# A change to a kernel

A Trainium2 kernel in Tile. Each change is traced through the code before it is run; then its result is given, and at the end why.

## The reference

~~~python
import jax, jax.numpy as jnp
from jax import lax
import numpy as np
D_MODEL = 1024
BATCH = 1
SEQ = 1024
DEPTH = 1
DEC_BATCH = 8
DEC_SEQ = 1
PAST_LEN = 8192
PAGE_SIZE = 128
EXPAND = 2
D_MIX = EXPAND * D_MODEL
W_A = D_MIX // 2
W_B = D_MIX - W_A
CONV_WIDTH = 31
B_HEADS = 8
B_HEAD_DIM = W_B // B_HEADS
CHUNK = 128
D_IN = 3 * W_A + 3 * W_B
EPS = 1e-6
kernel_name = "hybrid_conv_chunkgmlp_decode_step"
def _rmsnorm(x, g):
    xf = x.astype(jnp.float32)
    y = xf * lax.rsqrt(jnp.mean(xf * xf, axis=-1, keepdims=True) + EPS)
    return (y * g.astype(jnp.float32)).astype(x.dtype)
def _layernorm(x, g, b):
    xf = x.astype(jnp.float32)
    mu = jnp.mean(xf, axis=-1, keepdims=True)
    var = jnp.mean(jnp.square(xf - mu), axis=-1, keepdims=True)
    y = (xf - mu) * lax.rsqrt(var + EPS)
    return (y * g.astype(jnp.float32) + b.astype(jnp.float32)).astype(x.dtype)
def _depthwise_conv_valid(x_padded, w, b):
    c = x_padded.shape[-1]
    out = lax.conv_general_dilated(
        x_padded, w[:, None, :].astype(x_padded.dtype), window_strides=(1,), padding="VALID",
        dimension_numbers=("NWC", "WIO", "NWC"), feature_group_count=c)
    return out + b
def _spatial_gate(v, w_s, b_s):
    L = v.shape[2]
    mask = jnp.tril(jnp.ones((L, L), dtype=bool))
    ws = jnp.where(mask[None], w_s[:, :L, :L], jnp.zeros((), w_s.dtype))
    out = jnp.einsum("hts,ncshd->ncthd", ws, v)
    return out + jnp.transpose(b_s[:, :L])[None, None, :, :, None]
def _layer(x, conv_buf, chunk_len, norm_g, w_in, conv_w, conv_b, a_ln_g, a_ln_b,
           b_ln_g, b_ln_b, w_s, b_s, w_out):
    n, t, _ = x.shape
    h = _rmsnorm(x, norm_g)
    z = h @ w_in
    a_val, a_gl, a_gate, b_u, b_v, b_gate = jnp.split(
        z, [W_A, 2 * W_A, 3 * W_A, 3 * W_A + W_B, 3 * W_A + 2 * W_B], axis=-1)
    a_in = a_val * jax.nn.sigmoid(a_gl)
    a_seq = jnp.concatenate([conv_buf, a_in], axis=1)
    a_conv = _depthwise_conv_valid(a_seq, conv_w, conv_b)
    a_out = jax.nn.silu(_layernorm(a_conv, a_ln_g, a_ln_b)) * jax.nn.silu(a_gate)
    new_buf = a_seq[:, -(CONV_WIDTH - 1):]
    vn = _layernorm(b_v, b_ln_g, b_ln_b)
    vc = vn.reshape(n, t // chunk_len, chunk_len, B_HEADS, B_HEAD_DIM)
    gated = _spatial_gate(vc, w_s, b_s).reshape(n, t, W_B)
    b_out = b_u * gated * jax.nn.silu(b_gate)
    y = x + jnp.concatenate([a_out, b_out], axis=-1) @ w_out
    return y, new_buf, b_v[:, -chunk_len:]
def setup_inputs(seed: int = 0) -> dict:
    key = jax.random.key(seed)
    ks = jax.random.split(key, 16)
    f32 = jnp.float32
    x_prompt = jax.random.normal(ks[0], (BATCH, SEQ, D_MODEL), f32)
    x_sample = jax.random.normal(ks[1], (DEC_BATCH, DEC_SEQ, D_MODEL), f32)
    state_conv = 0.5 * jax.random.normal(ks[2], (DEPTH, DEC_BATCH, CONV_WIDTH - 1, W_A), f32)
    norm_g = 1.0 + 0.01 * jax.random.normal(ks[3], (DEPTH, D_MODEL), f32)
    w_in = jax.random.normal(ks[4], (DEPTH, D_MODEL, D_IN), f32) * D_MODEL ** -0.5
    conv_w = jax.random.normal(ks[5], (DEPTH, CONV_WIDTH, W_A), f32) * CONV_WIDTH ** -0.5
    conv_b = 0.01 * jax.random.normal(ks[6], (DEPTH, W_A), f32)
    a_ln_g = 1.0 + 0.01 * jax.random.normal(ks[7], (DEPTH, W_A), f32)
    a_ln_b = 0.01 * jax.random.normal(ks[8], (DEPTH, W_A), f32)
    b_ln_g = 1.0 + 0.01 * jax.random.normal(ks[9], (DEPTH, W_B), f32)
    b_ln_b = 0.01 * jax.random.normal(ks[10], (DEPTH, W_B), f32)
    w_s = jax.random.normal(ks[11], (DEPTH, B_HEADS, CHUNK, CHUNK), f32) * CHUNK ** -0.5
    b_s = 1.0 + 0.01 * jax.random.normal(ks[12], (DEPTH, B_HEADS, CHUNK), f32)
    w_out = jax.random.normal(ks[13], (DEPTH, D_MIX, D_MODEL), f32) * (0.5 * D_MIX ** -0.5)
    final_g = 1.0 + 0.01 * jax.random.normal(ks[14], (D_MODEL,), f32)
    return {"x_prompt": x_prompt, "x_sample": x_sample, "state_conv": state_conv,
            "norm_g": norm_g, "w_in": w_in, "conv_w": conv_w, "conv_b": conv_b,
            "a_ln_g": a_ln_g, "a_ln_b": a_ln_b, "b_ln_g": b_ln_g, "b_ln_b": b_ln_b,
            "w_s": w_s, "b_s": b_s, "w_out": w_out, "final_g": final_g}
def reference(x_prompt, x_sample, state_conv, norm_g, w_in, conv_w, conv_b, a_ln_g, a_ln_b,
              b_ln_g, b_ln_b, w_s, b_s, w_out, final_g):
    hp = x_prompt
    hs = x_sample
    conv_p, conv_s, v_p, v_s = [], [], [], []
    for l in range(DEPTH):
        params = (norm_g[l], w_in[l], conv_w[l], conv_b[l], a_ln_g[l], a_ln_b[l],
                  b_ln_g[l], b_ln_b[l], w_s[l], b_s[l], w_out[l])
        zero_buf = jnp.zeros((hp.shape[0], CONV_WIDTH - 1, W_A), hp.dtype)
        hp, cb_p, vr_p = _layer(hp, zero_buf, CHUNK, *params)
        hs, cb_s, vr_s = _layer(hs, state_conv[l].astype(hs.dtype), hs.shape[1], *params)
        conv_p.append(cb_p)
        conv_s.append(cb_s)
        v_p.append(vr_p)
        v_s.append(vr_s)
    y_prompt = _rmsnorm(hp, final_g)
    y_sample = _rmsnorm(hs, final_g)
    conv_state_prompt = jnp.stack(conv_p, axis=0)
    conv_state_sample = jnp.stack(conv_s, axis=0)
    chunk_v_prompt = jnp.stack(v_p, axis=0)
    chunk_v_sample = jnp.stack(v_s, axis=0)
    return (y_prompt, y_sample, conv_state_prompt, conv_state_sample, chunk_v_prompt, chunk_v_sample)
_first_inputs = setup_inputs
def setup_inputs(seed=0):
    import zlib
    import numpy as np
    out = dict(_first_inputs(seed))
    spreads = {}
    factors = {}
    for name, (base, spread) in spreads.items():
        noise = np.random.default_rng([zlib.crc32(name.encode()), seed]).standard_normal(out[name].shape)
        drawn = base * np.exp(spread * noise) if base else spread * noise
        out[name] = __import__('jax').numpy.asarray(drawn.astype(out[name].dtype))
    for name, factor in factors.items():
        out[name] = (out[name] * factor).astype(out[name].dtype)
    return out
_narrow_inputs = setup_inputs
def setup_inputs(seed=0):
    out = dict(_narrow_inputs(seed))
    wider = {'norm_g': 6.33,
     'conv_b': 12.0,
     'a_ln_g': 12.0,
     'a_ln_b': 12.0,
     'b_ln_g': 12.0,
     'b_ln_b': 12.0,
     'b_s': 12.0,
     'final_g': 6.44}
    for name, times in wider.items():
        mean = out[name].mean()
        out[name] = (mean + times * (out[name] - mean)).astype(out[name].dtype)
    return out
_drawn_inputs = setup_inputs
def setup_inputs(seed=0):
    import zlib
    import numpy as np
    out = dict(_drawn_inputs(seed))
    spreads = {}
    factors = {'a_ln_g': 3.144, 'a_ln_b': 3.979, 'b_ln_g': 3.311, 'b_ln_b': 3.472}
    for name, (base, spread) in spreads.items():
        noise = np.random.default_rng([zlib.crc32(name.encode()), seed]).standard_normal(out[name].shape)
        drawn = base * np.exp(spread * noise) if base else spread * noise
        out[name] = __import__('jax').numpy.asarray(drawn.astype(out[name].dtype))
    for name, factor in factors.items():
        out[name] = (out[name] * factor).astype(out[name].dtype)
    return out
~~~

## The kernel

This version passes the check below. Parts that the changes do not touch are left out, as marked.

~~~python
from collections import deque
from contextlib import ExitStack
import concourse.bass as bass
import concourse.tile as tile
from concourse import mybir
from concourse._compat import with_exitstack
from concourse.masks import make_identity
F32 = mybir.dt.float32
F32R = mybir.dt.float32r
AF = mybir.ActivationFunctionType
ALU = mybir.AluOpType
D = 1024
NP_ = 1024
NS = 8
NT = NP_ + NS
KT = 8
PW = 258
NG = 3
GWS = (384, 384, 264)
GO = (0, 384, 768)
WDS = ((128, 128, 128), (128, 128, 128), (128, 128, 8))
GS = tuple(slice(o, o + w) for o, w in zip(GO, GWS))
CW = 31
H = CW - 1
EPS = 1e-6
NF = 13
NU = 51
MMT = 0.12
KEEP_C = (4, 5, 6, 7)
RAW_C = (6, 7)
KEEP_G = (6, 7)
PRODS = (((1, 0), "nB11", "a"), ((1, 1), "nT3", "e"), ((2, 0), "T2", "b"), ((2, 1), "nB21", "a"),
         ((3, 0), "T1", "b"), ((3, 1), "nT4", "c"), ((4, 0), "nB22", "b"))
@with_exitstack
def body(ctx, tc, xT, w_in, w_out, state, stateT, conv_w, vecs, wsT, w00, b_s,
         yT, csT, cs_s, cv_p, cv_s):
    nc = tc.nc
    cpool = ctx.enter_context(tc.tile_pool(name="cpool", bufs=1))
    pool = ctx.enter_context(tc.tile_pool(name="pool", bufs=1))
    psp = ctx.enter_context(tc.tile_pool(name="psp", bufs=1, space=bass.MemoryType.PSUM))
    dpool = ctx.enter_context(tc.tile_pool(name="dpool", bufs=1, space=bass.MemoryType.DRAM))
    def U(shape, name, dt=F32):
        return pool.tile(shape, dt, tag="u", name=name, bufs=NU)
    def PS(tag, name):
        return psp.tile([128, 2, 512], F32, tag="p" + tag, name=name, bufs=1)
    def C(shape, name, dt=F32):
        return cpool.tile(shape, dt, name=name)
    def DR(shape, name):
        return dpool.tile(shape, F32, tag=name, name=name, bufs=1)
    V = nc.vector
    A = nc.scalar
    T = nc.tensor
    G = nc.gpsimd
    SP = nc.sync
    ident = C([128, 128], "ident")
    make_identity(nc, ident)
    ones_m = C([128, 128], "ones_m")
    G.memset(ones_m, 1.0 / D)
    nhalf = C([128, 16], "nhalf")
# ... lines 60 to 70 left out
    rs = C([128, 3, 9], "rs")
    CB, AG, AB, BG, BB, NGC, FG = range(7)
    est = {"pe": 0.0, "dve": 0.0}
    def dve(c):
        est["dve"] = max(est["dve"], est["pe"]) + c
    fill = deque()
    outq = deque()
    slotno = [0]
    opened = []
    def later(fn, wait=2):
        outq.append((slotno[0] + wait, fn))
    def pump(margin=1.0, pe_ok=False):
        while fill and est["dve"] < est["pe"] + margin:
            kind, cost, fn = fill[0]
            if kind == "bar":
                if not opened:
                    return
                fill.popleft()
                continue
            if kind == "delay":
                if fn is None and margin < 1e8:
                    fill[0] = (kind, cost, est["pe"] + cost)
                    return
                if margin < 1e8 and est["pe"] < fn:
                    return
                fill.popleft()
                continue
            if kind == "pe" and not pe_ok:
                return
            fill.popleft()
            fn()
            if kind == "pe":
                est["pe"] += cost
            else:
                dve(cost)
    def slot_end():
        slotno[0] += 1
        while outq and outq[0][0] <= slotno[0]:
            outq.popleft()[1]()
# ... lines 110 to 113 left out
    N_U = len(units)
    R, HL = {}, {}
# ... lines 116 to 121 left out
    SUMS = {"S1": ((3, 0), (4, 1), (3, 1)), "S3": ((1, 1), (1, 0), (4, 1)), "S2": ((2, 0), (1, 0), (3, 0)),
            "S4": ((4, 0), (2, 1), (2, 0))}
    def wsum(u, name):
        (oi, oh), (ai, ah), (bi, bh) = SUMS[name]
        V.tensor_tensor(out=R[u, oi][:, oh, :], in0=R[u, ai][:, ah, :], in1=R[u, bi][:, bh, :], op=ALU.add)
        dve(0.62)
    def whigh(u, i):
        if i == 4:
            t = U([128, 2, 512], f"HL{u}_4", F32R)
            h, l = t[:, 0:1, :], t[:, 1:2, :]
        else:
            h = U([128, 2, 512], f"H{u}_{i}", F32R)
            l = U([128, 2, 512], f"L{u}_{i}", F32R)
        HL[u, i] = (h, l)
        A.activation(h, R[u, i][:, 0:1, :] if i == 4 else R[u, i], AF.Copy)
    def wlow(u, i):
        h, l = HL[u, i]
        V.tensor_tensor(out=l, in0=R[u, i][:, 0:1, :] if i == 4 else R[u, i], in1=h, op=ALU.subtract)
        dve(0.62 if i == 4 else 1.15)
    def wsplit(u, i):
        whigh(u, i)
        wlow(u, i)
    X = {}
    F = {}
    xr = {}
    def load_x(p, q):
        X[p, q] = U([128, 2, 2, PW], f"x{p}_{q}")
        SP.dma_start(X[p, q].rearrange("p t a c -> p t (a c)"),
                     xT[256 * q:256 * q + 256, 2 * PW * p:2 * PW * (p + 1)].rearrange("(t p) s -> p t s", p=128))
    CN = PW // 3
    xsq = {}
    def square_x(p, q):
        sq = U([128, 2, 2, PW], f"xsq{p}_{q}")
        A.activation(sq, X[p, q], AF.Square)
        xsq[p, q] = sq
    def sum_x(p):
        for q in range(1, 4):
            V.tensor_tensor(out=xsq[p, 0], in0=xsq[p, 0], in1=xsq.pop((p, q)), op=ALU.add)
        dve(3.5)
    def sum_x_dma(p):
        for a, b in ((0, 1), (2, 3), (0, 2)):
            G.dma_start(xsq[p, a], xsq.pop((p, b)), accum_op=ALU.add)
    def stat_x(p, ps):
        sq = xsq.pop((p, 0))
        for c in range(6):
            for t in range(2):
                T.matmul(ps[:CN, 0, c:c + 1], lhsT=sq[:, t, c // 3, CN * (c % 3):CN * (c % 3) + CN], rhs=ones_m[:, :1],
                         start=t == 0, stop=t == 1)
    def rstd_x(p, ps):
        V.tensor_scalar(out=xrs[:CN, p, :6], in0=ps[:CN, 0, :6], scalar1=EPS, scalar2=None, op0=ALU.add)
        G.tensor_tensor(out=xrs[:CN, p, 6:], in0=xrs[:CN, p, :6], in1=nhalf[:CN, :6], op=ALU.pow)
    def bcast_x(p, ps):
        for c in range(6):
            T.matmul(ps[:, c // 3, CN * (c % 3):CN * (c % 3) + CN], lhsT=xrs[:CN, p, 6 + c:7 + c].to_broadcast([CN, 128]),
                     rhs=ident[:CN, :CN], start=True, stop=True)
        xr[p] = U([128, 2, PW], f"xr{p}")
        A.activation(xr[p], ps[:, :, :PW], AF.Copy)
    def warm(n):
        p = PS("e", f"warm{slotno[0]}_{n}")
        for _ in range(n):
            T.matmul(p[:, 0, :128], lhsT=ones_m, rhs=ident, start=True, stop=True)
    def scale_x(p, q):
        for t in range(2):
            V.scalar_tensor_tensor(out=X[p, q][:, t], in0=X[p, q][:, t],
                                   scalar=vec[:, NGC, 2 * q + t:2 * q + t + 1], in1=xr[p], op0=ALU.mult, op1=ALU.mult)
        dve(1.3)
    raw = {}
    NEG = {"nB11": (0, 0), "nB21": (1, 0), "nB22": (1, 1)}
    def xpre(p, name):
        h = U([128, 4, PW], f"h{name}_{p}", F32R)
        l = U([128, 4, PW], f"l{name}_{p}", F32R)
        F[name, p] = (h, l)
        if name in NEG:
            kh, a = NEG[name]
            for j in range(2):
                A.activation(h[:, 2 * j:2 * j + 2, :], X[p, 2 * kh + j][:, :, a, :], AF.Copy, scale=-1.0)
            return
        t = U([128, 4, PW], f"t{name}_{p}")
        for j in range(2):
            tj = t[:, 2 * j:2 * j + 2, :]
            B11, B12 = (X[p, j][:, :, a, :] for a in range(2))
            B21, B22 = (X[p, 2 + j][:, :, a, :] for a in range(2))
            x0, x1, op = {"nT3": lambda: (B12, B22, ALU.subtract),
                          "T2": lambda: (B11, raw["nT3"][:, 2 * j:2 * j + 2, :], ALU.subtract),
                          "T1": lambda: (B12, B11, ALU.subtract),
                          "nT4": lambda: (B21, raw["T2"][:, 2 * j:2 * j + 2, :], ALU.subtract)}[name]()
            V.tensor_tensor(out=tj, in0=x0, in1=x1, op=op)
        raw[name] = t
        A.activation(h, t, AF.Copy)
        dve(1.21)
    def xpost(p, name):
        h, l = F[name, p]
        if name in NEG:
            kh, a = NEG[name]
            for j in range(2):
                V.scalar_tensor_tensor(out=l[:, 2 * j:2 * j + 2, :], in0=X[p, 2 * kh + j][:, :, a, :], scalar=-1.0,
                                       in1=h[:, 2 * j:2 * j + 2, :], op0=ALU.mult, op1=ALU.subtract)
            dve(1.22)
            return
        V.tensor_tensor(out=l, in0=raw[name], in1=h, op=ALU.subtract)
        dve(1.15)
    Z = {}
    def prod(i, lanes, kts):
        (wi, wh), name, bank = PRODS[i]
        z = Z[bank]
        for kt in kts:
            cs = slice(kt * 128, kt * 128 + 128)
            for (we, xe) in ((0, 0), (0, 1), (1, 0)):
                for s, (u, p) in enumerate(lanes):
                    first = bank in "ae" and i < 2 and kt == 0 and we == 0 and xe == 0
                    T.matmul(z[:, s, :PW], lhsT=HL[u, wi][we][:, wh, cs], rhs=F[name, p][xe][:, kt, :],
                             start=first, stop=(kt == 3 and we == 1), skip_group_check=True)
                    est["pe"] += MMT
    row = {}
    def spots(lanes, tiles, z, lohi):
        def block(t, s):
            return t[:, s:s + NT].rearrange("q (a b c) -> q a b c", a=2, b=2)
# ... lines 239 to 243 left out
    FUNC = {"P": AF.Sigmoid, "v": AF.Copy, "B": AF.Silu, "G": AF.Silu}
# ... lines 245 to 253 left out
    def evac0(lanes, z, lohi):
        for sl, src, dst in spots(lanes, rows(lanes, 0), z, lohi):
            A.activation(dst, src, FUNC[units[lanes[0][0]][0]], scale=-1.0)
# ... lines 257 to 268 left out
    vsD = DR([8, D], "vsD")
    Ssum = [None]
    cc = {}
    lnc = {}
    def lnload(k):
        lnc[k] = U([128, NT], f"lc{k}")
        SP.dma_start(lnc[k], cD[k])
    def acc_item(k):
        def acc():
            c = cc.pop(k)
            if k in RAW_C:
                lnc[k] = c
            if k == 7:
                V.tensor_tensor(out=Ssum[0], in0=Ssum[0], in1=c, op=ALU.add)
                lnload(0)
                lnload(1)
                return
            if k == 0:
                Ssum[0] = U([128, NT], "ssum")
                G.dma_start(Ssum[0], c)
            else:
                G.dma_start(Ssum[0], c, accum_op=ALU.add)
            if k not in RAW_C:
                G.dma_start(cD[k], c)
        fill.append(("dve", 1.15 if k == 7 else 0.0, acc))
    def conv_items(k, ap):
        st = {}
        HN = NP_ // 2
        others = [0] + list(range(2 * NF + 1, CW))
        def start():
# ... lines 299 to 305 left out
            st["c"] = c
            st["m"] = [U([128, HN], f"m{k}"), c[:, :HN], c[:, HN:NP_]]
            for e in range(3):
                A.activation(st["m"][e], src(e, 0), AF.Copy, scale=wt(e, 0))
        fill.append(("dve", 1.25, start))
        def src(e, i):
            return ap[:, 2 + 2 * i:2 + 2 * i + NP_:2] if e == 0 else st["d"][:, e - 1, i:i + HN]
        def wt(e, i):
            return cws[:, k, i:i + 1] if e == 0 else cw[:, k, 2 * i + e:2 * i + e + 1]
        def taps(i, e):
            def f():
                V.scalar_tensor_tensor(out=st["m"][e], in0=src(e, i), scalar=wt(e, i), in1=st["m"][e],
                                       op0=ALU.mult, op1=ALU.add)
            return f
        def gtap(n):
            def f():
                j = others[n]
                p = U([128, NP_], f"prod{k}_{j}")
                pv = p.rearrange("q (e m) -> q e m", e=2)
                av = ap[:, j:j + NP_].rearrange("q (m e) -> q e m", e=2)
                if n == 0:
                    A.activation(pv, av, AF.Identity, scale=cw[:, k, j:j + 1], bias=vec[:, CB, k:k + 1])
                else:
                    A.activation(pv, av, AF.Copy, scale=cw[:, k, j:j + 1])
                if n == 0:
                    st["g"] = p
                else:
                    G.dma_start(st["g"], p, accum_op=ALU.add)
            return f
        n = 0
        for i in range(1, NF):
            while n < len(others) and (n * (NF - 3) < i * len(others) or k == 7 and n <= i):
                fill.append(("dve", 0.0, gtap(n)))
                n += 1
            for e in range(3):
                fill.append(("dve", 0.665, taps(i, e)))
            if i == 3 and k:
                acc_item(k - 1)
        def fin():
            c = cc[k] = st.pop("c")
            m = st.pop("m")
            V.scalar_tensor_tensor(out=c[:, NP_:], in0=ap[:, H + NP_:H + NT], scalar=cw[:, k, H:CW],
                                   in1=csmp[:, k, :], op0=ALU.mult, op1=ALU.add)
            for e in range(2):
                V.tensor_tensor(out=m[1 + e], in0=m[0], in1=m[1 + e], op=ALU.add)
            g = st.pop("g")
            if k < 7:
                G.dma_start(c[:, :NP_], g, accum_op=ALU.add)
            else:
                V.tensor_tensor(out=c[:, :NP_], in0=c[:, :NP_], in1=g, op=ALU.add)
        fill.append(("dve", 1.4 if k < 7 else 2.6, fin))
    ln = {}
    mixa = {}
    def ln_items():
        order = (7, 6, 0, 1, 2, 3, 4, 5)
        acc_item(7)
        def mean():
            ln["m"] = U([128, NT], "lnmean")
            p = PS("e", "lnm")
            for q in range(2):
                T.matmul(p[:, q, :], lhsT=ones_m, rhs=Ssum[0][:, 512 * q:512 * q + 512], start=True, stop=True)
            A.activation(ln["m"][:, :NP_].rearrange("p (a b) -> p a b", a=2), p, AF.Copy)
            p = PS("e", "lnms")
            T.matmul(p[:, 0, :NS], lhsT=ones_m, rhs=Ssum[0][:, NP_:], start=True, stop=True)
            A.activation(ln["m"][:, NP_:], p[:, 0, :NS], AF.Copy)
            ln["q"] = U([128, NT], "lnq")
            dve(2.0)
        fill.append(("delay", 1.0, None))
        fill.append(("pe", 2.0, mean))
        def cen(k):
            def f():
                c = lnc[k]
                if k < 4:
                    lnload(k + 2)
                V.tensor_tensor(out=c, in0=c, in1=ln["m"], op=ALU.subtract)
                if k == order[0]:
                    A.activation(ln["q"], c, AF.Square)
                else:
                    ln["s", k] = U([128, NT], f"lns{k}")
                    A.activation(ln["s", k], c, AF.Square)
                if k in KEEP_C:
                    mixa[k] = c
                else:
                    later(lambda: SP.dma_start(ccD[k], lnc.pop(k)), 2)
            return f
        def qacc(k):
            def f():
                V.tensor_tensor(out=ln["q"], in0=ln["q"], in1=ln.pop(("s", k)), op=ALU.add)
            return f
        for n, k in enumerate(order):
            fill.append(("dve", 1.15, cen(k)))
            if n >= 2:
                fill.append(("dve", 1.15, qacc(order[n - 1])))
        fill.append(("dve", 1.15, qacc(order[7])))
        def var():
            p = PS("e", "lnv")
            for c in range(9):
                n = 128 if c < 8 else NS
                T.matmul(p[:n, 0, c:c + 1], lhsT=ln["q"][:, 128 * c:128 * c + n], rhs=ones_m[:, :1],
                         start=True, stop=True)
            V.tensor_scalar(out=rs[:, 0, :8], in0=p[:, 0, :8], scalar1=EPS, scalar2=None, op0=ALU.add)
            V.tensor_scalar(out=rs[:NS, 0, 8:9], in0=p[:NS, 0, 8:9], scalar1=EPS, scalar2=None, op0=ALU.add)
            G.tensor_tensor(out=rs[:, 1, :8], in0=rs[:, 0, :8], in1=nhalf[:, :8], op=ALU.pow)
            G.tensor_tensor(out=rs[:NS, 1, 8:9], in0=rs[:NS, 0, 8:9], in1=nhalf[:NS, :1], op=ALU.pow)
            ln["v"] = True
        fill.append(("dve", 0.0, split_next))
        fill.append(("delay", 0.5, None))
        fill.append(("pe", 2.0, var))
        fill.append(("dve", 0.0, split_next))
        fill.append(("delay", 2.0, None))
        fill.append(("bar", 0.0, None))
        fill.append(("pe", 2.5, ln_bc))
        for k in range(10):
            if k < 8:
                fill.append(("dve", 1.15, lambda k=k: mixa_norm(k)))
            if 1 <= k < 9:
                fill.append(("dve", 1.3, lambda k=k - 1: mixa_gate(k)))
            if k >= 2:
                fill.append(("dve", 0.0, lambda k=k - 2: low_m(0, k)))
    def ln_bc():
        ln["r"] = U([128, NT], "lnr")
        p = PS("e", "lnb")
        for c in range(8):
            T.matmul(p[:, c // 4, 128 * (c % 4):128 * (c % 4) + 128], lhsT=rs[:, 1, c:c + 1].to_broadcast([128, 128]),
                     rhs=ident, start=True, stop=True)
        A.activation(ln["r"][:, :NP_].rearrange("p (a b) -> p a b", a=2), p, AF.Copy)
        p = PS("e", "lnbs")
        T.matmul(p[:, 0, :NS], lhsT=rs[:NS, 1, 8:9].to_broadcast([NS, 128]), rhs=ident[:NS, :NS], start=True, stop=True)
        A.activation(ln["r"][:, NP_:], p[:, 0, :NS], AF.Copy)
        for k in range(3):
            mixa_load(k)
    def mixa_load(k):
        while outq:
            slot_end()
        if k not in KEEP_C:
            mixa[k] = U([128, NT], f"ma{k}")
            SP.dma_start(mixa[k], ccD[k])
        if k not in KEEP_G:
            ln["g", k] = U([128, NT], f"sg{k}")
            SP.dma_start(ln["g", k], sgD[k])
    def mixa_norm(k):
        V.tensor_tensor(out=mixa[k], in0=mixa[k], in1=ln["r"], op=ALU.mult)
        A.activation(mixa[k], mixa[k], AF.Silu, scale=vec[:, AG, k:k + 1], bias=vec[:, AB, k:k + 1])
        if k < 5:
            mixa_load(k + 3)
    def mixa_gate(k):
        a, g = mixa.pop(k), ln.pop(("g", k))
        gv = g[:, :NP_].rearrange("q (m e) -> q m e", e=2)
        V.tensor_tensor(out=gv, in0=a[:, :NP_].rearrange("q (e m) -> q m e", e=2), in1=gv, op=ALU.mult)
        V.tensor_tensor(out=g[:, NP_:], in0=a[:, NP_:], in1=g[:, NP_:], op=ALU.mult)
        mixa[k] = g
        high_m(0, k)
    vs_ = {}
    def v_work(j, vts):
        va = [U([128, 4, 256], f"va{j}_{q}") for q in range(2)]
        if j == 0:
            vs_["t"] = U([NS, D], "vsm")
        def part(e):
            def f():
                p = PS("e", f"vp{j}_{e}").rearrange("p q (c d) -> p q c d", c=4)
                for c in range(8):
                    T.transpose(p[:, c // 4, c % 4, :], vts[e][:, 128 * c:128 * c + 128], ident)
                for q in range(2):
                    A.activation(va[q][:, :, 128 * e:128 * e + 128], p[:, q], AF.Copy)
                est["pe"] += 0.88
            return f
        def smp():
            p = PS("e", f"vps{j}")
            for e in range(2):
                T.transpose(p[:NS, 0, 128 * e:128 * e + 128], vts[e][:, NP_:], ident)
            A.activation(vs_["t"][:, 256 * j:256 * j + 256], p[:NS, 0, :256], AF.Copy)
            est["pe"] += 0.22
            for c in range(8):
                V.bn_stats(st6[:, c, j, :], va[c // 4][:, c % 4, :])
            dve(8 * 0.35)
            def st():
                SP.dma_start(cv_p[:, 256 * j:256 * j + 256], va[1][:, 3, :])
                for q in range(2):
                    SP.dma_start(vD[j][:, 4 * q:4 * q + 4].rearrange("p c e d -> p c (e d)"), va[q])
            later(st)
            if j == 3:
                v_aggr()
        return [part(0), part(1), smp]
    def v_aggr():
        later(lambda: SP.dma_start(cv_s, vs_["t"]), 0)
        for c in range(8):
            V.bn_aggr(mv[:, c, :], st6[:, c, :, :])
        for q in range(2):
            V.bn_stats(st6s[:, q, :], vs_["t"][:, 512 * q:512 * q + 512])
        V.bn_aggr(mv[:NS, 8, :], st6s)
        dve(4.0)
        for (n, a, b) in ((128, 0, 8), (NS, 8, 9)):
            V.tensor_scalar(out=rs[:n, 0, a:b], in0=mv[:n, a:b, 1], scalar1=EPS, scalar2=None, op0=ALU.add)
            G.tensor_tensor(out=rs[:n, 1, a:b], in0=rs[:n, 0, a:b], in1=nhalf[:n, :b - a], op=ALU.pow)
        for (n, a, b) in ((128, 0, 8), (NS, 8, 9)):
            V.scalar_tensor_tensor(out=rs[:n, 2, a:b], in0=mv[:n, a:b, 0], scalar=-1.0, in1=rs[:n, 1, a:b],
                                   op0=ALU.mult, op1=ALU.mult)
        vs_["n"] = U([NS, D], "vsn")
        A.activation(vs_["n"], vs_["t"], AF.Identity, scale=rs[:NS, 1, 8:9], bias=rs[:NS, 2, 8:9])
        later(lambda: SP.dma_start(vsD, vs_.pop("n")))
    vh, wc = {}, {}
    def v_load(h):
        if h < 8:
            j, e = divmod(h, 2)
            vh[h] = U([128, 8, 128], f"vh{h}")
            SP.dma_start(vh[h], vD[j][:, :, e, :])
            wc[h] = pool.tile([128, 3, 128], F32, tag="wc", name=f"wc{h}", bufs=2)
            SP.dma_start(wc[h][:, 0:2, :], wcD[:, h])
            SP.dma_start(wc[h][:NS, 2, :], vsD[:, 128 * h:128 * h + 128])
    def v_norm(h, cs):
        for c in cs:
            A.activation(vh[h][:, c, :], vh[h][:, c, :], AF.Identity, scale=rs[:, 1, c:c + 1],
                         bias=rs[:, 2, c:c + 1])
    t2 = {}
    def gate_work(h):
        t = U([128, NT], f"t2_{h}")
        t2[h] = t
        ps = {}
        def main():
            p = ps["m"] = PS("e", f"gp{h}")
            for c in range(8):
                T.matmul(p[:, c // 4, 128 * (c % 4):128 * (c % 4) + 128], lhsT=vh[h][:, c, :], rhs=wc[h][:, 0, :],
                         start=True, stop=True)
            est["pe"] += 1.8
        def main_v():
            V.scalar_tensor_tensor(
                out=t[:, :NP_].rearrange("p (c d) -> p c d", c=8),
                in0=ps["m"].rearrange("p q (c d) -> p (q c) d", c=4),
                scalar=vec[:, BG, h:h + 1], in1=wc[h][:, 1:2, :].to_broadcast([128, 8, 128]),
                op0=ALU.mult, op1=ALU.add)
            dve(1.2)
        def smp():
            p = ps["s"] = PS("e", f"gs{h}")
            T.matmul(p[:, 0, :NS], lhsT=wc[h][:NS, 2, :], rhs=dW[:, h, :], start=True, stop=True)
            est["pe"] += 0.22
# ... lines 541 to 576 left out
    osq = {}
# ... lines 578 to 580 left out
    def load_w(s):
        if s < len(ow):
            half, nt = ow[s]
            wr[s] = U([128, KT * 128], f"wr{s}")
            SP.dma_start(wr[s], w_out[half, nt].rearrange("p k n -> p (k n)"))
    def split_w(s):
        if s < len(ow):
            nsplit[0] = s + 1
            r = wr.pop(s)
            wh[s] = U([128, KT * 128], f"wh{s}", F32R)
            A.activation(wh[s], r, AF.Copy)
            wl[s] = U([128, KT * 128], f"wl{s}", F32R)
            V.tensor_tensor(out=wl[s], in0=r, in1=wh[s], op=ALU.subtract)
            dve(1.15)
    def load_m(kt):
        mr[kt] = U([128, NT], f"mr{kt}")
        SP.dma_start(mr[kt], mbD[kt])
    def high_m(half, kt):
        src = mr[kt] if half else mixa[kt]
        h = U([128, NT], f"mh{half}{kt}", F32R)
        l = U([128, NT], f"ml{half}{kt}", F32R)
        m_[half, kt] = (h, l)
        A.activation(h, src, AF.Copy)
    def low_m(half, kt):
        src = mr.pop(kt) if half else mixa.pop(kt)
        h, l = m_[half, kt]
        V.tensor_tensor(out=l, in0=src, in1=h, op=ALU.subtract)
        dve(1.15)
    def prep_m(half, kt):
        high_m(half, kt)
        low_m(half, kt)
    nsplit = [0]
    def split_next(to=7):
        if nsplit[0] <= to and nsplit[0] in wr:
            split_w(nsplit[0])
    def mmo(z, s, g, kts):
        half = ow[s][0]
        for kt in kts:
            cs = slice(kt * 128, kt * 128 + 128)
            for (w, e) in ((wh[s], 0), (wh[s], 1), (wl[s], 0)):
                T.matmul(z, lhsT=w[:, cs], rhs=m_[half, kt][e][:, GS[g]],
                         start=(kt == 0 and e == 0 and w is wh[s]), stop=(kt == KT - 1 and w is wl[s]),
                         skip_group_check=True)
                est["pe"] += GWS[g] / 2450.0
    def load_y(nt):
        yt[nt] = U([128, NT], f"yt{nt}")
        SP.dma_start(yt[nt], xT[128 * nt:128 * nt + 128, :])
    def evac_h(nt, z, c):
        y = yt[nt]
        if z is not None:
            yy = y[:, :768].rearrange("p (a b) -> p a b", a=2)
            V.tensor_tensor(out=yy, in0=z[:, :, :384], in1=yy, op=ALU.add)
            dve(0.9)
        else:
            V.tensor_tensor(out=y[:, GS[2]], in0=c, in1=y[:, GS[2]], op=ALU.add)
            dve(0.4)
    def evac_o(g, nt):
        y = yt[nt][:, GS[g]]
        V.tensor_tensor(out=y, in0=po.pop((g, nt)), in1=y, op=ALU.add)
        if nt == 0:
            osq[g] = U([128, 2, GWS[g]], f"osq{g}")
        q = osq[g]
        A.activation(q[:, min(nt, 1), :], y, AF.Square)
        if 0 < nt < 7 + (g < 2):
            V.tensor_tensor(out=q[:, 0, :], in0=q[:, 0, :], in1=q[:, 1, :], op=ALU.add)
        dve(0.9)
    CHS = tuple(tuple((128 * c, n) for c, n in enumerate(w)) for w in WDS)
    def stat_o(g, tag):
        p = PS(tag, f"ov{g}")
        es = (0,) if g < 2 else (0, 1)
        for c, (o, n) in enumerate(CHS[g]):
            for e in es:
                T.matmul(p[:n, 0, c:c + 1], lhsT=osq[g][:, e, o:o + n], rhs=ones_m[:, :1], start=e == 0,
                         stop=e == es[-1])
        for c0, c1, n in ((0, 3, 128),) if g < 2 else ((0, 2, 128), (2, 3, NS)):
            V.tensor_scalar(out=rs[:n, 0, c0:c1], in0=p[:n, 0, c0:c1], scalar1=EPS, scalar2=None, op0=ALU.add)
            G.tensor_tensor(out=rs[:n, 1, c0:c1], in0=rs[:n, 0, c0:c1], in1=nhalf[:n, :c1 - c0], op=ALU.pow)
    def bcast_o(g, tag):
        p = PS(tag, f"ob{g}")
        for c, (o, n) in enumerate(CHS[g]):
            T.matmul(p[:, 0, o:o + n], lhsT=rs[:n, 1, c:c + 1].to_broadcast([n, 128]), rhs=ident[:n, :n],
                     start=True, stop=True)
        po[g, "r"] = p[:, 0, :GWS[g]]
    def norm_o(g, nts):
        for nt in nts:
            y = yt[nt][:, GS[g]]
            V.scalar_tensor_tensor(out=y, in0=y, scalar=vec[:, FG, nt:nt + 1], in1=po[g, "r"], op0=ALU.mult,
                                   op1=ALU.mult)
            def put(nt=nt, y=y):
                SP.dma_start(yT[128 * nt:128 * nt + 128, GS[g]], y)
            if g < 2:
                oq.append(put)
            else:
                put()
            dve(0.5)
    oq = deque()
    def spatial_a():
        wst = U([128, 8, 128], "wst")
        SP.dma_start(wst, wsT)
        SP.dma_start(w00t, w00.to_broadcast([8, 8]))
        bsb = U([128, 8, 128], "bsb")
        SP.dma_start(bsb, b_s.to_broadcast([128, 8, 128]))
        stt = [U([128, 4, 8, H], f"stt{q}") for q in range(2)]
        for q in range(2):
            SP.dma_start(stt[q], stateT[:, 4 * q:4 * q + 4])
        SP.dma_start(cs_s, state[:, 1:, :])
        return wst, bsb, stt
    def spatial_b(stt):
# ... lines 689 to 692 left out
        V.tensor_tensor(out=csmp, in0=csmp, in1=vec[:, CB, :, None].to_broadcast([128, 8, 8]), op=ALU.add)
        V.tensor_tensor(out=dW, in0=ident[:8, None, :8].to_broadcast([8, 8, 8]),
                        in1=w00t[:, :, None].to_broadcast([8, 8, 8]), op=ALU.mult)
        dve(5.0)
    def spatial_c(wst):
        G.affine_select(out=wst, in_=wst, pattern=[[0, 8], [1, 128]], compare_op=ALU.is_ge, fill=0.0,
                        base=0, channel_multiplier=-1)
# ... lines 700 to 704 left out
    def spatial_c2(sp):
        wst, bsb, stt, p = sp
        cg = U([128, 8, 128], "cg")
        for h in range(8):
            V.tensor_scalar(out=cg[:, h, :], in0=p[:, h // 4, 128 * (h % 4):128 * (h % 4) + 128],
                            scalar1=vec[:, BB, h:h + 1], scalar2=float(D), op0=ALU.mult, op1=ALU.mult)
        V.tensor_tensor(out=cg, in0=cg, in1=bsb, op=ALU.add)
        dve(3.0)
        def st():
            SP.dma_start(wcD[:, :, 0, :], wst)
            SP.dma_start(wcD[:, :, 1, :], cg)
        later(st)
    steps = [((0, 0), (1, 0)), ((0, 1), (1, 1))] + [((u, 0), (u, 1)) for u in range(2, N_U)]
    with tc.manual_schedule():
        def both(*fns):
            for f in fns:
                for u in range(2):
                    f(u)
        for q in range(4):
            load_x(0, q)
        for u in range(2):
            wload(u, 1)
        SP.dma_start(vec, vecs)
        for i in (4, 3, 2):
            for u in range(2):
                wload(u, i)
        for q in range(4):
            load_x(1, q)
        SP.dma_start(cw, conv_w)
        for t in "bc":
            p = PS(t, "warm" + t)
            for s in range(2):
                T.matmul(p[:, s, :PW], lhsT=ones_m, rhs=ident[:, :1].to_broadcast([128, PW]), start=True, stop=True)
        for q in range(4):
            square_x(0, q)
        sum_x(0)
        warm(16)
        p = PS("e", "xst0")
        stat_x(0, p)
        both(lambda u: wsum(u, "S3"), lambda u: whigh(u, 1))
        rstd_x(0, p)
        both(lambda u: wsum(u, "S1"), lambda u: wlow(u, 1), lambda u: wsum(u, "S2"))
        bcast_x(0, PS("e", "xbc0"))
        warm(10)
        scale_x(0, 0)
        scale_x(0, 1)
        xpre(0, "nB11")
        for q in range(4):
            square_x(1, q)
        sum_x_dma(1)
        xpost(0, "nB11")
        scale_x(0, 2)
        scale_x(0, 3)
        xpre(0, "nT3")
        xpre(0, "T2")
        xpost(0, "nT3")
        def start_x(si, slot):
            if si == 0:
                if slot == 0:
                    both(lambda u: whigh(u, 2))
                    xpost(0, "T2")
                    xpre(0, "nB21")
                    both(lambda u: wlow(u, 2))
                if slot == 1:
                    xpost(0, "nB21")
                    xpre(0, "T1")
                    both(lambda u: whigh(u, 3))
                if slot == 2:
                    xpre(0, "nT4")
                    xpost(0, "T1")
                    both(lambda u: wlow(u, 3))
                if slot == 3:
                    ps = PS("e", "xst1")
                    stat_x(1, ps)
                    both(lambda u: wsum(u, "S4"), lambda u: whigh(u, 4))
                    rstd_x(1, ps)
                    xpost(0, "nT4")
                    both(lambda u: wlow(u, 4))
                    xpre(0, "nB22")
                if slot == 4:
                    bcast_x(1, PS("e", "xbc1"))
                if slot == 5:
                    xpost(0, "nB22")
                    scale_x(1, 0)
                    scale_x(1, 1)
                    xpre(1, "nB11")
                if slot == 6:
                    xpost(1, "nB11")
                    scale_x(1, 2)
                    scale_x(1, 3)
                    xpre(1, "nT3")
            else:
                if slot == 0:
                    xpre(1, "T2")
                    xpost(1, "nT3")
                    xpre(1, "nB21")
                    xpost(1, "T2")
                if slot == 1:
                    xpre(1, "T1")
                    xpost(1, "nB21")
                    xpre(1, "nT4")
                    xpost(1, "T1")
                if slot == 2:
                    xpre(1, "nB22")
                    xpost(1, "nT4")
                if slot == 3:
                    xpost(1, "nB22")
        nprep = 2
        prev = None
        mixk = [0]
        for si, lanes in enumerate(steps):
# ... lines 816 to 824 left out
            for slot in range(7):
# ... lines 826 to 837 left out
                if nxt is not None:
# ... lines 839 to 843 left out
                    if slot == (3 if own else 4):
                        wsum(nxt, "S2")
                    if slot == (3 if own else 4):
                        whigh(nxt, 1)
                    if slot == 4:
                        wlow(nxt, 1)
                    elif slot == 5:
                        whigh(nxt, 2)
                        wsum(nxt, "S4")
                    elif slot == 6:
                        wlow(nxt, 2)
                if slot == 6:
                    n2 = 2 if si == 0 else u + 2 if own else 3
                    if n2 < N_U:
                        for i in (4, 3, 1):
                            wload(n2, i)
                prod(slot, lanes, range(0, 2))
                if slot == 0 and prev:
                    pl, zb = prev
                    evac0(pl, zb, 1)
                    if si != 1:
                        for uu in dict.fromkeys(x for x, _ in pl):
                            work.extend(finish(uu))
                pe_ok = 3 <= slot
                if kind == "B" and slot == 4:
                    gw[1]()
                if kind == "B" and slot == 6:
                    gw[3]()
                if si == 2 and slot == 5:
                    spatial_c2(sp_a)
                pump(1.4, pe_ok=pe_ok)
                prod(slot, lanes, range(2, 4))
                if slot == 0:
                    zb = PS("b", f"zb{si}")
                    A.activation(zb[:, :, :PW], Z["a"][:, :, :PW], AF.Copy)
                    Z["b"] = zb
                elif slot == 1:
                    p7 = pool.tile([128, 2, PW], F32, tag="p7", name=f"p7_{si}", bufs=1)
                    A.activation(p7, Z["e"][:, :, :PW], AF.Copy)
                    Z.pop("e")
                elif slot == 2:
                    zc = PS("c", f"zc{si}")
                    A.activation(zc[:, :, :PW], Z["b"][:, :, :PW], AF.Copy)
                    Z["c"] = zc
                elif slot == 3:
                    evac0(lanes, Z.pop("a"), 0)
                elif slot == 4:
                    evac1(lanes, Z["b"], p7, 1)
                elif slot == 5:
                    evac1(lanes, Z.pop("c"), p7, 0)
                elif slot == 6:
                    prev = (lanes, Z.pop("b"))
                for i in range(1, 5):
                    if wi == i and si != 0 and (whf == 1 or i == 4):
                        for uu in dict.fromkeys(x for x, _ in lanes):
                            HL.pop((uu, i))
                if 3 <= slot and work and slot < 6:
                    work.popleft()()
                if si == 1 and slot == 5:
                    V.tensor_tensor(out=cws, in0=cw[:, :, 1:2 * NF:2], in1=cw[:, :, 2:2 * NF + 1:2], op=ALU.add)
                    sp_a = spatial_a()
                if si == 2 and slot == 3:
                    sp_a += (spatial_c(sp_a[0]),)
                if si == 2 and slot == 6:
                    spatial_b(sp_a[2])
                    sp_a = None
                if own and si + 1 < len(steps) and units[u + 1][0] == "B":
                    h = units[u + 1][1]
                    if slot == (2 if h == 0 else 0):
# ... lines 913 to 922 left out
                        gw[2]()
                if si == len(steps) - 1:
                    if slot < 4:
                        load_m(2 * slot)
                        load_m(2 * slot + 1)
                    if 1 <= slot < 4:
                        load_w(slot - 1)
                    if 1 <= slot < 3:
                        load_y(slot - 1)
                    if slot == 4:
                        split_w(0)
                    if slot >= 4:
                        for kt in range(max(0, 2 * slot - 9), 2 * slot - 7):
                            prep_m(1, kt)
                pump(pe_ok=pe_ok)
                slot_end()
        pl, zb = prev
        evac0(pl, zb, 1)
        finish(N_U - 1)
        while outq:
            slot_end()
        opened.append(True)
        for kt in (5, 6, 7):
            prep_m(1, kt)
        zc = None
        pend = []
        for s in range(8):
            nt = ow[s][1]
            z = PS("ab"[nt % 2], f"pz{nt}")
            if nt % 2 == 0:
                zc = PS("c", f"pzc{nt}")
            load_w(s + 3)
            if nt < 6:
                load_y(nt + 2)
            for g in range(NG):
                dst = z[:, g, :384] if g < 2 else zc[:, nt % 2, :264]
                mmo(dst, s, g, range(0, 4))
                if g == 0:
                    if s:
                        wh.pop(s - 1)
                        wl.pop(s - 1)
                    for x in pend:
                        evac_h(*x)
                    pend = []
                    if nsplit[0] <= s + 1:
                        split_w(s + 1)
                pump(3.0 if nt < 7 else 1e9, nt < 7)
                mmo(dst, s, g, range(4, 8))
                pump(3.0 if nt < 7 else 1e9, nt < 7)
                while outq:
                    slot_end()
            pend = [(nt, z, None)]
            if nt % 2:
                pend += [(nt - 1, None, zc[:, 0, :264]), (nt, None, zc[:, 1, :264])]
# ... lines 977 to 1019 left out
_INS = ["xT", "w_in", "w_out", "state", "stateT", "conv_w", "vecs", "wsT", "w00", "b_s"]
_OUTS = [("yT", (1024, 1032)), ("csT", (1024, 38)), ("cs_s", (8, 29, 1024)), ("cv_p", (128, 1024)),
         ("cv_s", (8, 1024))]
def kernel(x_prompt, x_sample, state_conv, norm_g, w_in, conv_w, conv_b, a_ln_g, a_ln_b, b_ln_g, b_ln_b,
# ... lines 1024 to 1027 left out
    def col(v):
        return np.asarray(v).reshape(8, 128).T
# ... lines 1030 to 1047 left out
    args = [nc.dram_tensor(n, arr[n].shape, mybir.dt.from_np(arr[n].dtype), kind="ExternalInput").ap() for n in _INS]
    args += [nc.dram_tensor(n, s, F32, kind="ExternalOutput").ap() for n, s in _OUTS]
# ... lines 1050 to 1058 left out
~~~

## The check

Each version is built for the chip and then run in the instruction-level simulator with its race detector on. The run must end, and the outputs must be finite and agree with the reference within bounds. A version can fail by a data race, a semaphore race, a deadlock, NaN or inf, wrong values, a read of memory that it has not written, or a refusal by the build. The simulator fills memory that was never written with NaN and refuses most reads of bytes that still belong to an earlier tile. Tile gives a tile its slot at its first write; tiles of one tag take their slots in the order in which the code first writes them, while other ready work may be reordered; a deadlock over slots is found when the kernel is built.

## Change 1, to the kernel above

~~~diff
--- before.py
+++ after.py
@@ -334,7 +334,7 @@
             return f
         n = 0
         for i in range(1, NF):
-            while n < len(others) and (n * (NF - 3) < i * len(others) or k == 7 and n <= i):
+            while n < len(others) and n * (NF - 3) < i * len(others):
                 fill.append(("dve", 0.0, gtap(n)))
                 n += 1
             for e in range(3):
@@ -359,19 +359,22 @@
     def ln_items():
         order = (7, 6, 0, 1, 2, 3, 4, 5)
         acc_item(7)
+        def mean_s():
+            ln["m"] = U([128, NT], "lnmean")
+            p = PS("e", "lnms")
+            T.matmul(p[:, 0, :NS], lhsT=ones_m, rhs=Ssum[0][:, NP_:], start=True, stop=True)
+            A.activation(ln["m"][:, NP_:], p[:, 0, :NS], AF.Copy)
         def mean():
-            ln["m"] = U([128, NT], "lnmean")
             p = PS("e", "lnm")
             for q in range(2):
                 T.matmul(p[:, q, :], lhsT=ones_m, rhs=Ssum[0][:, 512 * q:512 * q + 512], start=True, stop=True)
             A.activation(ln["m"][:, :NP_].rearrange("p (a b) -> p a b", a=2), p, AF.Copy)
-            p = PS("e", "lnms")
-            T.matmul(p[:, 0, :NS], lhsT=ones_m, rhs=Ssum[0][:, NP_:], start=True, stop=True)
-            A.activation(ln["m"][:, NP_:], p[:, 0, :NS], AF.Copy)
             ln["q"] = U([128, NT], "lnq")
             dve(2.0)
         fill.append(("delay", 1.0, None))
-        fill.append(("pe", 2.0, mean))
+        fill.append(("pe", 0.2, mean_s))
+        fill.append(("delay", 0.2, None))
+        fill.append(("pe", 1.8, mean))
         def cen(k):
             def f():
                 c = lnc[k]
@@ -405,16 +408,17 @@
                          start=True, stop=True)
             V.tensor_scalar(out=rs[:, 0, :8], in0=p[:, 0, :8], scalar1=EPS, scalar2=None, op0=ALU.add)
             V.tensor_scalar(out=rs[:NS, 0, 8:9], in0=p[:NS, 0, 8:9], scalar1=EPS, scalar2=None, op0=ALU.add)
+            G.tensor_tensor(out=rs[:NS, 1, 8:9], in0=rs[:NS, 0, 8:9], in1=nhalf[:NS, :1], op=ALU.pow)
             G.tensor_tensor(out=rs[:, 1, :8], in0=rs[:, 0, :8], in1=nhalf[:, :8], op=ALU.pow)
-            G.tensor_tensor(out=rs[:NS, 1, 8:9], in0=rs[:NS, 0, 8:9], in1=nhalf[:NS, :1], op=ALU.pow)
-            ln["v"] = True
         fill.append(("dve", 0.0, split_next))
         fill.append(("delay", 0.5, None))
         fill.append(("pe", 2.0, var))
         fill.append(("dve", 0.0, split_next))
         fill.append(("delay", 2.0, None))
         fill.append(("bar", 0.0, None))
-        fill.append(("pe", 2.5, ln_bc))
+        fill.append(("pe", 0.2, ln_bcs))
+        fill.append(("delay", 0.2, None))
+        fill.append(("pe", 2.0, ln_bc))
         for k in range(10):
             if k < 8:
                 fill.append(("dve", 1.15, lambda k=k: mixa_norm(k)))
@@ -422,16 +426,17 @@
                 fill.append(("dve", 1.3, lambda k=k - 1: mixa_gate(k)))
             if k >= 2:
                 fill.append(("dve", 0.0, lambda k=k - 2: low_m(0, k)))
+    def ln_bcs():
+        ln["r"] = U([128, NT], "lnr")
+        p = PS("e", "lnbs")
+        T.matmul(p[:, 0, :NS], lhsT=rs[:NS, 1, 8:9].to_broadcast([NS, 128]), rhs=ident[:NS, :NS], start=True, stop=True)
+        A.activation(ln["r"][:, NP_:], p[:, 0, :NS], AF.Copy)
     def ln_bc():
-        ln["r"] = U([128, NT], "lnr")
         p = PS("e", "lnb")
         for c in range(8):
             T.matmul(p[:, c // 4, 128 * (c % 4):128 * (c % 4) + 128], lhsT=rs[:, 1, c:c + 1].to_broadcast([128, 128]),
                      rhs=ident, start=True, stop=True)
         A.activation(ln["r"][:, :NP_].rearrange("p (a b) -> p a b", a=2), p, AF.Copy)
-        p = PS("e", "lnbs")
-        T.matmul(p[:, 0, :NS], lhsT=rs[:NS, 1, 8:9].to_broadcast([NS, 128]), rhs=ident[:NS, :NS], start=True, stop=True)
-        A.activation(ln["r"][:, NP_:], p[:, 0, :NS], AF.Copy)
         for k in range(3):
             mixa_load(k)
     def mixa_load(k):
@@ -500,9 +505,11 @@
         for (n, a, b) in ((128, 0, 8), (NS, 8, 9)):
             V.scalar_tensor_tensor(out=rs[:n, 2, a:b], in0=mv[:n, a:b, 0], scalar=-1.0, in1=rs[:n, 1, a:b],
                                    op0=ALU.mult, op1=ALU.mult)
-        vs_["n"] = U([NS, D], "vsn")
-        A.activation(vs_["n"], vs_["t"], AF.Identity, scale=rs[:NS, 1, 8:9], bias=rs[:NS, 2, 8:9])
-        later(lambda: SP.dma_start(vsD, vs_.pop("n")))
+        def norm():
+            vs_["n"] = U([NS, D], "vsn")
+            A.activation(vs_["n"], vs_["t"], AF.Identity, scale=rs[:NS, 1, 8:9], bias=rs[:NS, 2, 8:9])
+            later(lambda: SP.dma_start(vsD, vs_.pop("n")), 1)
+        later(norm, 3)
     vh, wc = {}, {}
     def v_load(h):
         if h < 8:
@@ -638,23 +645,25 @@
         y = yt[nt][:, GS[g]]
         V.tensor_tensor(out=y, in0=po.pop((g, nt)), in1=y, op=ALU.add)
         if nt == 0:
-            osq[g] = U([128, 2, GWS[g]], f"osq{g}")
+            osq[g] = U([128, 2, 384], f"osq{g}")
+            if g == 2:
+                G.memset(osq[g][:, :, GWS[g]:], 0.0)
         q = osq[g]
-        A.activation(q[:, min(nt, 1), :], y, AF.Square)
+        w = GWS[g]
+        A.activation(q[:, min(nt, 1), :w], y, AF.Square)
         if 0 < nt < 7 + (g < 2):
-            V.tensor_tensor(out=q[:, 0, :], in0=q[:, 0, :], in1=q[:, 1, :], op=ALU.add)
+            V.tensor_tensor(out=q[:, 0, :w], in0=q[:, 0, :w], in1=q[:, 1, :w], op=ALU.add)
         dve(0.9)
     CHS = tuple(tuple((128 * c, n) for c, n in enumerate(w)) for w in WDS)
     def stat_o(g, tag):
         p = PS(tag, f"ov{g}")
         es = (0,) if g < 2 else (0, 1)
-        for c, (o, n) in enumerate(CHS[g]):
+        for c in range(3):
             for e in es:
-                T.matmul(p[:n, 0, c:c + 1], lhsT=osq[g][:, e, o:o + n], rhs=ones_m[:, :1], start=e == 0,
+                T.matmul(p[:, 0, c:c + 1], lhsT=osq[g][:, e, 128 * c:128 * c + 128], rhs=ones_m[:, :1], start=e == 0,
                          stop=e == es[-1])
-        for c0, c1, n in ((0, 3, 128),) if g < 2 else ((0, 2, 128), (2, 3, NS)):
-            V.tensor_scalar(out=rs[:n, 0, c0:c1], in0=p[:n, 0, c0:c1], scalar1=EPS, scalar2=None, op0=ALU.add)
-            G.tensor_tensor(out=rs[:n, 1, c0:c1], in0=rs[:n, 0, c0:c1], in1=nhalf[:n, :c1 - c0], op=ALU.pow)
+        V.tensor_scalar(out=rs[:, 0, :3], in0=p[:, 0, :3], scalar1=EPS, scalar2=None, op0=ALU.add)
+        G.tensor_tensor(out=rs[:, 1, :3], in0=rs[:, 0, :3], in1=nhalf[:, :3], op=ALU.pow)
     def bcast_o(g, tag):
         p = PS(tag, f"ob{g}")
         for c, (o, n) in enumerate(CHS[g]):
@@ -741,9 +750,8 @@
         warm(16)
         p = PS("e", "xst0")
         stat_x(0, p)
-        both(lambda u: wsum(u, "S3"), lambda u: whigh(u, 1))
         rstd_x(0, p)
-        both(lambda u: wsum(u, "S1"), lambda u: wlow(u, 1), lambda u: wsum(u, "S2"))
+        both(lambda u: wsum(u, "S3"), lambda u: whigh(u, 1), lambda u: wsum(u, "S1"), lambda u: wlow(u, 1), lambda u: wsum(u, "S2"))
         bcast_x(0, PS("e", "xbc0"))
         warm(10)
         scale_x(0, 0)
@@ -774,16 +782,16 @@
                     xpost(0, "T1")
                     both(lambda u: wlow(u, 3))
                 if slot == 3:
+                    both(lambda u: wsum(u, "S4"), lambda u: whigh(u, 4))
+                    xpost(0, "nT4")
+                    xpre(0, "nB22")
+                if slot == 4:
                     ps = PS("e", "xst1")
                     stat_x(1, ps)
-                    both(lambda u: wsum(u, "S4"), lambda u: whigh(u, 4))
                     rstd_x(1, ps)
-                    xpost(0, "nT4")
                     both(lambda u: wlow(u, 4))
-                    xpre(0, "nB22")
-                if slot == 4:
+                if slot == 5:
                     bcast_x(1, PS("e", "xbc1"))
-                if slot == 5:
                     xpost(0, "nB22")
                     scale_x(1, 0)
                     scale_x(1, 1)
@@ -871,7 +879,8 @@
                     gw[3]()
                 if si == 2 and slot == 5:
                     spatial_c2(sp_a)
-                pump(1.4, pe_ok=pe_ok)
+                if si < len(steps) - 1 or slot < 5:
+                    pump(1.4, pe_ok=pe_ok)
                 prod(slot, lanes, range(2, 4))
                 if slot == 0:
                     zb = PS("b", f"zb{si}")
@@ -932,9 +941,10 @@
                     if slot == 4:
                         split_w(0)
                     if slot >= 4:
-                        for kt in range(max(0, 2 * slot - 9), 2 * slot - 7):
+                        for kt in range(3 * slot - 12, min(8, 3 * slot - 9)):
                             prep_m(1, kt)
-                pump(pe_ok=pe_ok)
+                if si < len(steps) - 1 or slot < 4:
+                    pump(pe_ok=pe_ok)
                 slot_end()
         pl, zb = prev
         evac0(pl, zb, 1)
@@ -942,8 +952,6 @@
         while outq:
             slot_end()
         opened.append(True)
-        for kt in (5, 6, 7):
-            prep_m(1, kt)
         zc = None
         pend = []
         for s in range(8):
~~~

### Trace

**Step 1. Hunks in order.**
- `gtap` loop: drops `or k == 7 and n <= i`. Touches when `prod7_j` (tag u) is made.
- `mean` splits into `mean_s` and `mean`, with a second delay. Touches PSUM tag pe and tile `lnmean`.
- `var`: swaps two G pows and drops `ln["v"]`.
- `ln_bc` splits into `ln_bcs` and `ln_bc`.
- `v_aggr`: the `vsn` activation moves into `later(norm, 3)`, and its store into `later(..., 1)`.
- `evac_o`/`stat_o`: `osq` becomes [128,2,384], with a memset of 264:384 for g=2, full-height matmuls and pow.
- Prologue: `rstd_x(0, p)` moves ahead of the S3 sums.
- `start_x`: `stat_x(1)` and `wlow(u,4)` move to slot 4, `bcast_x(1)` to slot 5.
- Last step: no pump in slots 5 and 6 (second pump: none in slot 4 either). `prep_m` runs 3 at a time and the tail loop goes.

**Step 2. Conv taps.** `others` is [0,27,28,29,30], length 5. The condition is 10n < 5i. i=1 admits n=0, i=3 n=1, i=5 n=2, i=7 n=3, i=9 n=4. All five are queued before i=12, so `fin` finds `st["g"]` complete. n=0 still sets `st["g"]` before any accumulate. Nothing is lost; k=7 now follows the schedule of the other k.

**Step 3. Mean split.** Does anything read `lnmean` before both parts? `mean_s` makes the tile and writes 1024:1032; `mean` writes 0:1024; `cen` comes behind both in the same deque. `ln["q"]` is still made in `mean`, before the first `cen`. A delay makes `pump` return, so other code may take PS("e") between the parts. Each part allocates, writes and reads its own PSUM tile inside one function, so no tile stays open across the gap. aside, both are kind "pe", run only with `pe_ok`; in the step loop that is slot >= 3, after `Z.pop("e")` in slot 1.

**Step 4. `ln_bcs`.** `ln["r"]` is created in `ln_bcs`, ahead of `ln_bc`, and `mixa_norm` is later. It reads rs[:8,1,8], written in `var`. The two pows touch column 8 and columns 0:8, so their swap is free. No printed line reads `ln["v"]`; lines 977 to 1019 are left out.

**Step 5. Can "pe" items be stranded?** At nt=7 the pump has `pe_ok` false, so a remaining `ln_bc` would block the queue. Before that there are 7*3*2=42 pumps. A full-width half `mmo` adds 12*384/2450=1.88, so s=0..6 give roughly 70 µs of PE estimate. The LN sums need about 18 and the norm, gate and low work about 29, with splits and evacuations near 18. The last "pe" item precedes the 29, so it has ample room. The two new 0.2 delays cost about a pump each. The removed pumps in slots 5 and 6 give up about 5.8 µs, but `prep_m` spends 3*1.15 and 2*1.15 there, three of the five (kt 5, 6, 7) being work that no longer sits after the loop. This closes by estimate.

**Step 6. `v_aggr`.** Does `vsD` get written before `v_load(0)` reads it? `work` pops at slots 3, 4, 5, so `smp` of j=3 and `v_aggr` run in slot 5, with slotno N. `norm` is due at N+3, the end of slot 0 of the next step. Inside `slot_end` it appends its store for N+4, the end of slot 1. Entries queued ahead by default waits are due by N+4 at latest (appended in slot 0 with slotno N+2), so the FIFO head does not hold the store. The guard `slot == (2 if h == 0 else 0)` places the h=0 work at slot 2. It cannot be slot 2 of the same step as `v_aggr`, since there even the `vsD` store of the passing version before the change, queued in slot 5, would come too late; the earliest is slot 2 of the next step, one slot after the store. The call itself is in left-out lines 913 to 922.

**Step 7. Operands of the deferred `norm`.** It reads `vs_["t"]`, still held, and rs rows 1 and 2, column 8. Writers of rs column 8 afterwards are in `var`, much later in program order. `vsm` lives about one slot longer and `vsn` moves to slots 0 and 1. Could 51 slots overflow? F holds 7*2*2=28 and one unit's HL 7; conv, row and weight tiles come on top, but `wload`, `rows` and `start` are left out, so no total can be formed. A residual risk, not a finding.

**Step 8. `osq`.** 2*384*4=3072 B, under the 4128 B of a `[128, NT]` tile of the same tag. For g=2 the memset writes both halves at 264:384. Half 0 gets :264 at nt=0, half 1 at nt=1..7. `stat_o` chunk 2 reads 256:384: eight real columns and 120 zeros. Are all rows of p written? Each matmul has 128 stationary columns, so p[:, 0, :3] is full. Unused rows give (0+1e-6)^-0.5=1000, finite, and `bcast_o` takes only rs[:8,1,2]. For g=2 the e=0, e=1 pair accumulates within one column before the next `start`. Clearing the bank's bits at the next column harms nothing: the Trainium skill's PSUM page says bits are cleared, not data. G touches SBUF only, as required. The memset and Square write disjoint columns.

**Step 9. Prologue and `start_x`.** `rstd_x(0)` needs only `stat_x(0)`. For p=1, slot 4 does stat and rstd, slot 5 does bcast then `scale_x(1,0)`, so `xr[1]` exists first. Tag pe is free after slot 1's p7 copy. `wlow(u,4)` at slot 4 precedes `prod(6)`; `xpre(0,"nB22")` in slot 3 precedes `xpost` in slot 5. `xsq[1,0]` lives one slot more: around slot 3 about 2+4 X, 14 F, 14 HL, 2 R, 1 raw, 1 xsq = 38 of 51.

**Step 10. `prep_m`.** Slot 4: range(0,3); slot 5: range(3,6); slot 6: range(6,8). All eight run once. `load_m` filled `mr` 0..7 in slots 0 to 3. Slot room: after `prod(4)`, F is down to 8 and HL to 3, while each `prep_m` nets one tile. Ample.

**Step 11. Weighing.** No fault is met in the printed lines. The riskiest access is the read of `vsD` by `v_load(0)`, one slot after its store; `2 if h == 0` closes it. Slot pressure from the longer-lived `vsm` and later `vsn` is the remaining doubt. The forecast is a pass.

Verdict before the run: it passes the check (chance of passing: 82 in 100).

### Result

The version passed the check.

## Why change 1 passed

A near version produced NaN or inf:

~~~text
NonfiniteError: vsD_123 has 1024 nan elements, 100%
~~~

From that version to this one:

~~~diff
--- before.py
+++ after.py
@@ -509,5 +509,5 @@
             vs_["n"] = U([NS, D], "vsn")
             A.activation(vs_["n"], vs_["t"], AF.Identity, scale=rs[:NS, 1, 8:9], bias=rs[:NS, 2, 8:9])
-            later(lambda: SP.dma_start(vsD, vs_.pop("n")))
+            later(lambda: SP.dma_start(vsD, vs_.pop("n")), 1)
         later(norm, 3)
     vh, wc = {}, {}
~~~

The fragile place is the DRAM tile `vsD`: `v_load(0)` reads it through `SP.dma_start(wc[h][:NS, 2, :], vsD[...])`, and the change moves its only printed write later. Take the slot counter as N when `v_aggr` runs, in slot 5. `later(norm, 3)` fires at N+3, the `slot_end()` of slot 0 in the next step. The passing version queues the store with wait 1, so it is issued at N+4, the end of slot 1. The guard `slot == (2 if h == 0 else 0)` puts the h=0 work in slot 2, likely including `v_load(0)`, whose call lies in left-out lines.

The near version lacked the `, 1`. The default `wait=2` gave N+5, the end of slot 2. That `slot_end()` follows the guarded block, so the load came first in code order. Tile orders accesses to the same bytes as the code states them and cannot move a store ahead of an earlier read of those bytes. The message, `vsD_123 has 1024 nan elements, 100%`, fits a read of memory never written: 1024 is the width of one row, or one head's 8 × 128 slice. The message does not name the reading instruction. Before the change the store was queued inside `v_aggr` and went out at N+2. The deciding rule comes from the code plus the simulator's NaN fill: the write must be issued before its first read.

On a chip. No chip run of this version is shown, and a pass in the simulator leaves that open.

The trace in hindsight. The forecast was right. Step 6 decided it: it counts `norm` at N+3 and the store at N+4, the end of slot 1, and checks that the queue head does not hold the store. The near run fails exactly when that count becomes N+5. Step 11 credits only `2 if h == 0`; the explicit wait of 1, counted in step 6, is equally needed. Step 6 rested on left-out lines for the `v_load(0)` call, step 7 left the slot total open, and step 5 closed by estimate. The pass settles both the slot-space doubt and the stranded-item doubt for this build in the simulator.

To carry over. When work that feeds a DRAM store is moved into a delayed queue, add the nested waits and compare the slot of the final store with the slot of the first load. A default wait inside an already delayed callback can push the write past its reader.
